# A change to a kernel

A Trainium2 kernel in Tile. Each change is traced through the code before it is run; then its result is given, and at the end why.

## The reference

~~~python
import numpy as np
def setup_inputs():
    batch, heads, seq, dim = 8, 12, 512, 64
    return {
        "Q": np.random.randn(batch, heads, seq, dim).astype(np.float32),
        "K": np.random.randn(batch, heads, seq, dim).astype(np.float32),
        "V": np.random.randn(batch, heads, seq, dim).astype(np.float32),
    }
def reference(Q: np.ndarray, K: np.ndarray, V: np.ndarray) -> np.ndarray:
    Q_feat = np.maximum(0, Q)
    K_feat = np.maximum(0, K)
    KV = np.einsum('bhkd,bhkv->bhdv', K_feat, V)
    K_sum = np.sum(K_feat, axis=2)
    numerator = np.einsum('bhqd,bhdv->bhqv', Q_feat, KV)
    denominator = np.einsum('bhqd,bhd->bhq', Q_feat, K_sum)
    return (numerator / (denominator[:, :, :, None] + 1e-10)).astype(np.float32)
import numpy as _np_drawn
_drawn = setup_inputs
def setup_inputs():
    _np_drawn.random.seed(103631162)
    return _drawn()
~~~

## The kernel

This version passes the check below.

~~~python
from concourse import mybir
import concourse.bass as bass
import concourse.tile as tile
def kernel_body(
    tc: tile.TileContext,
    Q: bass.AP,
    K: bass.AP,
    V: bass.AP,
    out: bass.AP,
):
    nc = tc.nc
    B, H, S, D = Q.shape
    assert D == 64
    P = 128
    D1, D4 = D + 1, D + 4
    R = S * 4 // P
    RQ = 2 * R
    U = RQ // 2
    NO = B * H // 8
    assert NO * 8 == B * H and R == 16
    RING = 6
    NOUT = 11
    RUNS = (1,) * 11
    HEAD = 5
    fp32 = mybir.dt.float32
    bf16 = mybir.dt.bfloat16
    Act = mybir.ActivationFunctionType
    Alu = mybir.AluOpType
    PE, PL, VE, AC, SP = nc.tensor, nc.gpsimd, nc.vector, nc.scalar, nc.sync
    def view(X):
        return X.rearrange("b h s d -> (b h s d)").rearrange("(n p f) -> n p f", p=P, f=RQ * D)
    Qr, Kr, Vr, Or = view(Q), view(K), view(V), view(out)
    def sb(name, shape, dt):
        return nc.alloc_sbuf_tensor(name, shape, dt)[:]
    handles = []
    def sems(*names):
        new = [nc.alloc_semaphore(n) for n in names]
        handles.extend(new)
        return new
    ident = sb("ident", [P, P], bf16)
    ident32 = sb("ident32", [P, P], fp32)
    mask_k = sb("mask_k", [P, 2], fp32)
    mask_v = sb("mask_v", [P, 2], fp32)
    mask_h = sb("mask_h", [P, 8, 2], fp32)
    k_all = sb("k_all", [P, RING, RQ, D], bf16)
    v_all = sb("v_all", [P, RING, RQ, D], bf16)
    q_all = sb("q_all", [P, RING + 1, U * P], bf16)
    o_sb = [sb(f"o_sb{i}", [P, RQ, D], fp32) for i in range(NOUT)]
    k8, v8 = o_sb[0], o_sb[1]
    q_sb = sb("q_sb", [P, U, P], bf16)
    qt_sb = sb("qt_sb", [P, U, P], bf16)
    kf = [sb(f"kf{i}", [P, R, 2, D], bf16) for i in range(2)]
    vo_all = sb("vo", [P, 2, R, 2, D4], bf16)
    vo = [vo_all[:, i] for i in range(2)]
    kvd = sb("kvd", [P, 8, 2 * D1], bf16)
    ot = sb("ot", [P, U, 8, 16], fp32)
    own = sb("own", [P, U, 8, 2], fp32)
    den = sb("den", [P, RQ], fp32)
    rec = [sb(f"rec{i}", [P, RQ], fp32) for i in range(2)]
    ps_kv = nc.alloc_psum_tensor("ps_kv", [P, 2, 512], fp32)[:]
    ps_q = [nc.alloc_psum_tensor(f"ps_q{i}", [P, 512], fp32)[:] for i in range(2)]
    ps_o = [nc.alloc_psum_tensor(f"ps_o{i}", [P, 1024], fp32)[:] for i in range(2)]
    ps_den = ps_q[1][:, 0:256].rearrange("p (u h c) -> p u h c", u=U, h=8)
    ID, STG, PR0, PR1, DEN, NRM0, NRM1, DV = sems(
        "id", "stg", "pr0", "pr1", "den", "nrm0", "nrm1", "dv")
    VC, KVD, OT = sems("vc", "kvd", "ot")
    CQ0, CQ1, CK0, CK1, CB0, CB1, CD, CO0, CO1 = sems(
        "cq0", "cq1", "ck0", "ck1", "cb0", "cb1", "cd", "co0", "co1")
    landed = {}
    ALL, LAST = sems("all", "last")
    stored = [sems(f"st{o}")[0] if o + NOUT < NO else ALL if o < NO - 2 else LAST for o in range(NO)]
    def land(name):
        landed[name], = sems(name)
        return landed[name]
    PE.addr_align(256, offset=0, max_nops=0)
    for eng, to, X, c in ((SP, k8, Kr, "k0"), (AC, v8, Vr, "v0")):
        d = eng.dma_start(out=to.rearrange("p r d -> p (r d)"), in_=X[0]).then_inc(land(c), 16)
        tc.no_tile_sem_insts.add(d.ins.name)
    tc.close()
    tc.compile()
    PL.addr_align(128, offset=112, max_nops=0)
    VE.addr_align(128, offset=120, max_nops=0)
    PL.dma_start(out=q_all[:, RING], in_=Qr[0], single_packet=True).then_inc(land("q0"), 16)
    run_of = {0: 0}
    def slot(o):
        return (o - 1) % RING if o > 0 else RING
    def load(o, n):
        last, to = o + n - 1 - RING, slot(o)
        for X, tile_, c, freed in ((Kr, k_all, "k", PR1), (Vr, v_all, "v", VC), (Qr, q_all, "q", None)):
            if last > 0 and freed:
                PL.wait_ge(freed, last + 1)
            t = tile_ if c == "q" else tile_.rearrange("p n r d -> p n (r d)")
            PL.dma_start(out=t[:, to:to + n], in_=X[o:o + n].rearrange("n p f -> p n f"),
                         single_packet=True).then_inc(land(f"{c}{o}"), 16)
        for i in range(o, o + n):
            run_of[i] = o
    def store(eng, o):
        eng.wait_ge(NRM1, o + 2)
        kw = {"single_packet": True} if eng is PL else {}
        eng.dma_start(out=Or[o], in_=o_sb[(o + 2) % NOUT].rearrange("p r d -> p (r d)"), **kw).then_inc(stored[o], 16)
    PL.memset(ident, 0.0).then_inc(ID, 1)
    PL.wait_ge(ID, 1)
    PL.affine_select(out=ident, in_=ident, compare_op=Alu.not_equal, fill=1.0, base=0,
                     pattern=[[-1, P]], channel_multiplier=1).then_inc(ID, 1)
    o, done = 1, 0
    for n in RUNS:
        while done < o + n - 1 - RING - HEAD + 1:
            store(PL, done)
            done += 1
        load(o, n)
        o += n
    assert o == NO
    for i in range(done, NO - 2):
        store(PL, i)
    for i in range(NO - 2, NO):
        store(SP, i)
    seen = set()
    def arrived(eng, c, o):
        s = landed[f"{c}{run_of[o]}"]
        if (eng.engine, s.num) not in seen:
            seen.add((eng.engine, s.num))
            eng.wait_ge(s, 16)
    def back(j):
        for v in range(8):
            t = PE.transpose(ps_o[j][:, P * v:P * v + P], ot[:, 8 * j + v].rearrange("p h c -> p (h c)"), ident32)
        t.then_inc((CB0, CB1)[j], 1)
    def into(i):
        PE.wait_ge(STG, i)
        for j in range(2):
            if j:
                PE.wait_ge(DEN, i)
            dst = ps_q[j].bitcast(bf16).rearrange("p (u f) -> p u f", u=U // 2)
            for u in range(U // 2):
                if j and u == U // 2 - 1:
                    PE.wait_ge(VC, i)
                t = PE.transpose(dst[:, u], q_sb[:, j * (U // 2) + u], ident)
            t.then_inc((CQ0, CQ1)[j], 1)
        for g in range(2):
            PE.wait_ge((PR0, PR1)[g], i)
            for r in range(R):
                for half in range(2):
                    rows = slice(64 * half, 64 * half + 64)
                    t = PE.matmul(ps_kv[:, half, 0:2 * (D + 2)].rearrange("p (t d) -> p t d", t=2),
                                  kf[g][rows, r].rearrange("p s d -> p (s d)"), vo[g][rows, r, :, 1:D4 - 1],
                                  start=(g == 0 and r == 0), stop=(g == 1 and r == R - 1), skip_group_check=True)
            t.then_inc((CK0, CK1)[g], 1)
    def turn(i):
        with PE.If(i < NO + 1):
            into(i)
        PE.wait_ge(OT, i)
        back(0)
        back(1)
        PE.wait_ge(KVD, i)
        for u in range(U):
            t = PE.matmul(ps_den[:, u], qt_sb[:, u], kvd[:, :, 0:2 * D1:2 * D1 - 1],
                          start=True, stop=True, skip_group_check=True)
        t.then_inc(CD, 1)
        q = qt_sb.rearrange("p u (h c) -> p u h c", h=8)
        for j in range(2):
            PE.wait_ge((NRM0, NRM1)[j], i)
            ps = ps_o[j].rearrange("p (h u c) -> p h u c", h=4, u=U)
            for h in range(4):
                t = PE.matmul(ps[:, h], kvd[:, 4 * j + h, 1:2 * D + 1], q[:, :, 4 * j + h, :],
                              start=True, stop=True, skip_group_check=True)
            t.then_inc((CO0, CO1)[j], 1)
    with PE.Fori(1, NO + 2) as i:
        turn(i)
    def v_rows(o, g):
        rows = slice(R * g, R * g + R)
        return v_all[:, slot(o), rows] if o > 0 else v8[:, rows]
    def k_rows(o, g):
        rows = slice(R * g, R * g + R)
        return k_all[:, slot(o), rows] if o > 0 else k8[:, rows]
    def v_scalar(o):
        arrived(AC, "v", o)
        if o == 0:
            AC.wait_ge(ID, 5)
        AC.activation(vo[0][:, :, 1, 2:D + 2], v_rows(o, 0), Act.Copy, scale=mask_v[:, 1:2]).then_inc(VC, 1)
    v_scalar(0)
    for o in range(NO):
        for j in range(2):
            AC.wait_ge((CQ0, CQ1)[j], o + 1)
            AC.activation(qt_sb[:, j * (U // 2):(j + 1) * (U // 2)],
                          ps_q[j].bitcast(bf16).rearrange("p (u f) -> p u f", u=U // 2), Act.Relu)
        AC.wait_ge(CK1, o + 1)
        for s in range(2):
            for c in range(2):
                t = AC.copy(
                    kvd[64 * c:64 * c + 64, s::2, c * D1:c * D1 + D1].rearrange("p (g t) d -> p g t d", t=2),
                    ps_kv[64 * s:64 * s + 64, :, 0:2 * (D + 2)].rearrange(
                        "p g (t d) -> p g t d", t=2)[:, :, :, c:c + D1])
        t.then_inc(KVD, 1)
        if o + 1 < NO:
            v_scalar(o + 1)
        for j in range(2):
            AC.wait_ge((CO0, CO1)[j], o + 1)
            t = AC.copy(ot[:, :, 4 * j:4 * j + 4],
                        ps_o[j].rearrange("p (h u c) -> p u h c", h=4, u=U))
        t.then_inc(OT, 1)
    AC.wait_ge(KVD, NO)
    AC.wait_ge(DEN, NO + 1)
    AC.sem_inc(KVD, 1)
    def prep(o, g):
        arrived(VE, "k", o)
        for s in range(2):
            VE.tensor_scalar(kf[g][:, :, s, :], k_rows(o, g), scalar1=0.0,
                             scalar2=mask_k[:, s:s + 1], op0=Alu.max, op1=Alu.mult)
        arrived(VE, "v", o)
        for t in range(1 + g):
            if t and o:
                VE.wait_ge(DV, 2 * o + DV0)
            x = VE.tensor_scalar(vo[g][:, :, t, 2:D + 2], v_rows(o, g), scalar1=mask_v[:, t:t + 1],
                                 scalar2=None, op0=Alu.mult)
        x.then_inc((PR0, PR1)[g], 1)
    def stage(o):
        arrived(VE, "q", o)
        VE.tensor_copy(q_sb.rearrange("p u f -> p (u f)"), q_all[:, slot(o)]).then_inc(STG, 1)
    def norm(o):
        dst = o_sb[(o + 2) % NOUT]
        if o >= NOUT:
            VE.wait_ge(stored[o - NOUT], 16)
        if o == NO - 1:
            VE.wait_ge(DV, 2 * o + 2 + DV0)
        if o == NOUT - 1:
            VE.wait_ge(VC, 1)
        for j in range(2):
            rs = slice(R * j, R * j + R)
            VE.wait_ge((CB0, CB1)[j], o + 2)
            VE.tensor_tensor(dst[:, rs], ps_o[j].rearrange("p (r d) -> p r d", d=D),
                             rec[o % 2][:, rs].unsqueeze(2).to_broadcast([P, R, D]),
                             op=Alu.mult).then_inc((NRM0, NRM1)[j], 1)
    def denominators(o):
        VE.wait_ge(CD, o + 1)
        VE.scalar_tensor_tensor(
            own.rearrange("p u h c -> p u (h c)"), ps_den.rearrange("p u h c -> p u (h c)"), 1e-10,
            mask_h.rearrange("p h c -> p (h c)").unsqueeze(1).to_broadcast([P, U, 16]),
            op0=Alu.add, op1=Alu.mult).then_inc(DEN, 1)
        VE.wait_ge(DEN, o + 2)
        VE.tensor_reduce(out=den.rearrange("p (u c) -> p u c", c=2), in_=own.rearrange("p u h c -> p u c h"),
                         op=Alu.add, axis=mybir.AxisListType.X).then_inc(DV, 1)
        VE.wait_ge(DV, 2 * o + 1 + DV0)
        VE.reciprocal(rec[o % 2], den).then_inc(DV, 1)
    VE.memset(kvd.rearrange("p h d -> p (h d)").bitcast(fp32), 0.0).then_inc(DEN, 1)
    VE.memset(ot.rearrange("p u h c -> p (u h c)"), 0.0).then_inc(OT, 1)
    VE.wait_ge(ID, 2)
    VE.tensor_copy(ident32, ident).then_inc(ID, 1)
    VE.wait_ge(ID, 3)
    VE.tensor_reduce(out=mask_v, in_=ident32.rearrange("p (a t b) -> p t a b", a=2, t=2),
                     op=Alu.add, axis=mybir.AxisListType.XY).then_inc(ID, 1)
    VE.tensor_reduce(out=mask_k, in_=ident32.rearrange("p (t s b) -> p s t b", t=4, s=2),
                     op=Alu.add, axis=mybir.AxisListType.XY).then_inc(NRM0, 1)
    VE.tensor_reduce(out=mask_h, in_=ident32.rearrange("p (h b) -> p h b", h=8).unsqueeze(2).to_broadcast([P, 8, 2, 16]),
                     op=Alu.add, axis=mybir.AxisListType.X).then_inc(NRM1, 1)
    VE.wait_ge(ID, 4)
    VE.tensor_copy(vo_all.rearrange("p g r t d -> p (g r) t d")[:, :, :, 1:D4 - 1][:, :, :, 0:D + 2:D1],
                   mask_v.unsqueeze(1).unsqueeze(3).to_broadcast([P, 2 * R, 2, 2])).then_inc(ID, 1)
    DV0 = 0
    VE.wait_ge(ID, 5)
    prep(0, 0)
    prep(0, 1)
    stage(0)
    for o in range(NO):
        if o + 1 < NO:
            VE.wait_ge(CK0, o + 1)
            prep(o + 1, 0)
            stage(o + 1)
        if o > 0:
            norm(o - 1)
        denominators(o)
        if o + 1 < NO:
            prep(o + 1, 1)
    norm(NO - 1)
    SP.wait_ge(CO1, NO + 1)
    SP.wait_ge(ALL, 16 * (NOUT - 2))
    SP.wait_ge(LAST, 32)
    used = sorted(s.num for s in handles)
    assert used == list(range(used[0], used[-1] + 1))
    SP.sem_clear(range(used[0], used[-1] + 1))
_INS = ['Q', 'K', 'V']
_OUTS = [((8, 12, 512, 64), 'float32')]
def kernel(**inputs):
    import numpy as _np
    import concourse.bacc as _bacc
    import concourse.tile as _tile
    from concourse import mybir as _mybir
    from concourse.bass_utils import run_bass_kernel_spmd as _run
    nc = _bacc.Bacc("TRN2", target_bir_lowering=False, num_devices=1)
    arrays, args = {}, []
    for name in _INS:
        a = _np.ascontiguousarray(inputs[name])
        if a.dtype.kind in "iu":
            a = a.astype(_np.int64)
        arrays[f"in_{name}_dram"] = a
        args.append(nc.dram_tensor(f"in_{name}_dram", a.shape, _mybir.dt.from_np(a.dtype), kind="ExternalInput").ap())
    for i, (shape, dtype) in enumerate(_OUTS):
        dt = _mybir.dt.from_np(_np.dtype(dtype))
        args.append(nc.dram_tensor(f"out_{i}_dram", shape, dt, kind="ExternalOutput").ap())
    with _tile.TileContext(nc) as tc:
        kernel_body(tc, *args)
    r = _run(nc, [arrays], core_ids=[0])
    got = tuple(r.results[0][f"out_{i}_dram"] for i in range(len(_OUTS)))
    return got[0]
~~~

## The check

Each version is built for the chip and then run in the instruction-level simulator with its race detector on. The run must end, and the outputs must be finite and agree with the reference within bounds. A version can fail by a data race, a semaphore race, a deadlock, NaN or inf, wrong values, a read of memory that it has not written, or a refusal by the build. The simulator fills memory that was never written with NaN and refuses most reads of bytes that still belong to an earlier tile. Tile gives a tile its slot at its first write; tiles of one tag take their slots in the order in which the code first writes them, while other ready work may be reordered; a deadlock over slots is found when the kernel is built.

## Change 1, to the kernel above

~~~diff
--- before.py
+++ after.py
@@ -61,13 +61,13 @@
     ps_q = [nc.alloc_psum_tensor(f"ps_q{i}", [P, 512], fp32)[:] for i in range(2)]
     ps_o = [nc.alloc_psum_tensor(f"ps_o{i}", [P, 1024], fp32)[:] for i in range(2)]
     ps_den = ps_q[1][:, 0:256].rearrange("p (u h c) -> p u h c", u=U, h=8)
+    ALL, LAST = sems("all", "last")
     ID, STG, PR0, PR1, DEN, NRM0, NRM1, DV = sems(
         "id", "stg", "pr0", "pr1", "den", "nrm0", "nrm1", "dv")
     VC, KVD, OT = sems("vc", "kvd", "ot")
     CQ0, CQ1, CK0, CK1, CB0, CB1, CD, CO0, CO1 = sems(
         "cq0", "cq1", "ck0", "ck1", "cb0", "cb1", "cd", "co0", "co1")
     landed = {}
-    ALL, LAST = sems("all", "last")
     stored = [sems(f"st{o}")[0] if o + NOUT < NO else ALL if o < NO - 2 else LAST for o in range(NO)]
     def land(name):
         landed[name], = sems(name)
@@ -271,11 +271,12 @@
             prep(o + 1, 1)
     norm(NO - 1)
     SP.wait_ge(CO1, NO + 1)
-    SP.wait_ge(ALL, 16 * (NOUT - 2))
-    SP.wait_ge(LAST, 32)
-    used = sorted(s.num for s in handles)
+    SP.wait_ge(ALL, 16 * (NOUT - 2) - 15)
+    used = sorted(s.num for s in handles if s.num not in (ALL.num, LAST.num))
     assert used == list(range(used[0], used[-1] + 1))
     SP.sem_clear(range(used[0], used[-1] + 1))
+    SP.wait_ge(ALL, 16 * (NOUT - 2)).then_inc(ALL, -16 * (NOUT - 2))
+    SP.wait_ge(LAST, 32).then_inc(LAST, -32)
 _INS = ['Q', 'K', 'V']
 _OUTS = [((8, 12, 512, 64), 'float32')]
 def kernel(**inputs):
~~~

### Trace

1. Hunks in order.
- Hunk 1: `ALL, LAST = sems("all", "last")` moves to the front of the allocations; it alters the semaphore numbers only.
- Hunk 2: SP's tail. The waits `ALL >= 16*(NOUT-2)` and `LAST >= 32` leave their place before `sem_clear`; `SP.wait_ge(ALL, 16 * (NOUT - 2) - 15)` takes it; `used` drops ALL and LAST; two full waits with negative `then_inc` follow the clear. Touched: ALL, LAST, every cleared semaphore. No buffer, bank or shape changes.

2. Numbers. B*H = 96, NO = 12, NOUT = 11, R = 16. `stored[o]`: o = 0 has 0+11 < 12, so `st0`; o = 1..9 take ALL; o = 10, 11 take LAST. Nine stores × 16 = 144 = 16*(11−2), and two × 16 = 32; both agree with the constants. The new wait is ALL >= 144 − 15 = 129.

3. Does the contiguity assert hold? ALL and LAST are now allocated first, then id…co1, st0, k0, v0, and later q0, k1, v1, q1 up to q11. The old assert shows the numbers are consecutive in one range; with the first two allocated left out, the rest remain one range at either direction of numbering. `assert used == list(range(...))` holds.

4. Who issues the ALL stores? In the RUNS loop, o + n − 1 − 6 − 5 + 1 = o − 10 with n = 1. For o = 1..10 this is ≤ 0; at o = 11 it is 1, so `store(PL, 0)` precedes `load(11, 1)`. Then `for i in range(done, NO - 2)` gives stores 1..9 on PL, each after `wait_ge(NRM1, o + 2)`, from o_sb[3]..o_sb[10] and o_sb[0] for o = 9. SP issues stores 10 and 11 after NRM1 >= 12 and 13.

5. What does 129 mean? The Trainium skill, "DMA: Bandwidth & Descriptors", states that on the GpSimd path all 16 engines each post a +1, and that only the full count says the data landed. Eight stores give at most 128, so 129 shows all nine were issued, hence PL has passed its last wait, `NRM1 >= 11`. That wait is not erased under PL by the clear. But 129 is no multiple of 16: it falls inside the ninth sixteen, and which engines' increments of which stores make it up differs from run to run. The same page warns of this for DMAs in flight that share one semaphore, and says to wait for multiples of 16. The wait can be met by different increments.

6. Is the clear ordered after every use of the cleared semaphores? SP waits NRM1 >= 13: the initial reduce gives 1, norm(o) gives o+2, norm(11) gives 13, VE's last instruction; VE's waits are behind it. `CO1 >= 13` is the last increment of PE's trip i = 13, after its waits on OT, KVD, NRM0, NRM1. That trip waits KVD >= 13: twelve from the loop plus `AC.sem_inc(KVD, 1)`, after AC's `DEN >= 13` wait. `st0` is met by `VE.wait_ge(stored[o - NOUT], 16)` in norm(11). PL's waits on PR1, VC and NRM1 are ordered before the clear only through ALL. On the chip 129 implies them, by step 5, but no single DMA's completion is named by that count, so this link rests on the ambiguous wait.

7. Do the decrements race? `SP.wait_ge(ALL, 144).then_inc(ALL, -144)` fires after all nine stores finish; ALL has no other waiter, since norm waits on `stored[0]` alone. LAST goes 32 → 0 in the same way. Both are outside the cleared range, so late DMA increments are not lost, and the outputs land before the end. Whether a wait may carry a negative `then_inc` of −144: the Trainium skill does not say; a refusal at build is a possibility that no printed line shows.

8. Can it hang? ALL reaches 129 and then 144 once NRM1 reaches 11, which comes before NRM1 = 13; nothing cleared is awaited afterwards by SP. Values are untouched: every load, matmul and store reads and writes as before.

9. Forecast. The one fault shown by the printed lines is the wait at 129 on ALL, a partial count over nine DMAs of 16 each, present on every schedule, with the clear depending on it. The negative increment is a lesser, unshown risk of refusal, met earlier if real. A pass would need the partial count accepted as ordering PL's last wait before the clear. A semaphore race at `SP.wait_ge(ALL, 16 * (NOUT - 2) - 15)` is expected.

Verdict before the run: it fails with a semaphore race (chance of passing: 22 in 100).

### Result

The version failed with a semaphore race.

~~~text
SemaphoreRace: SP (I-775) waits for semaphore $100 all >= 129, which can be met part-way through Pool (I-140) (incremented it to 16), Pool (I-142) (incremented it to 32), Pool (I-144) (incremented it to 48), Pool (I-146) (incremented it to 64), Pool (I-148) (incremented it to 80), Pool (I-150) (incremented it to 96), Pool (I-152) (incremented it to 112), Pool (I-154) (incremented it to 128), Pool (I-156) (incremented it to 144): on hardware the wait may pass before all of it has landed.
~~~

## Trying a fix

Step 5 of the trace found this fault: SP's I-775 waits for `all` at `16 * (NOUT - 2) - 15` = 129, between the 128 and 144 of the nine Pool stores I-140 to I-156. The repair must prove otherwise that PL has passed its last `NRM1` wait; one `ID` increment from PL does.

~~~diff
--- before.py
+++ after.py
@@ -113,4 +113,5 @@
     for i in range(done, NO - 2):
         store(PL, i)
+    PL.sem_inc(ID, 1)
     for i in range(NO - 2, NO):
         store(SP, i)
@@ -272,5 +273,5 @@
     norm(NO - 1)
     SP.wait_ge(CO1, NO + 1)
-    SP.wait_ge(ALL, 16 * (NOUT - 2) - 15)
+    SP.wait_ge(ID, 6)
     used = sorted(s.num for s in handles if s.num not in (ALL.num, LAST.num))
     assert used == list(range(used[0], used[-1] + 1))
~~~

`ID` gets two counts from PL and three from VE at setup, so the new one makes 6. It follows PL's last wait, `NRM1 >= 11`, which lies behind every earlier wait on `ID`. SP can then clear while stores are still landing; ALL and LAST are awaited only at 144 and 32. The remaining risk is the negative increments, which the build seems to accept but the run may not have reached, or the detector's view of the extra `ID` increment. Chance of passing: 80 in 100.

The patched version stopped with an error in the simulator.

~~~text
RuntimeError: Attempt to update semaphore #100 all but it's being used by a software dma
~~~

### A second try, on top of the first

The semaphore race at 129 is gone, and another fault that it hid now shows. The message names `all`, #100, and refuses an update of it because a software DMA uses it. PL issues stores 1 to 9 of `stored[o]` on ALL, so these are the software DMAs. The only engine instruction that updates ALL is SP's last but one line, `.then_inc(ALL, -16 * (NOUT - 2))`, an increment of -144, added by the change; the kernel before it reset ALL with `SP.sem_clear`. The repair must reset ALL by a clear, after its full wait for 144. LAST is raised by SP's stores 10 and 11 and is not in the message, but takes the same idiom, so one clear over both numbers serves. They are allocated by one call, hence adjacent. The early clear of the other semaphores stays.

~~~diff
--- before.py
+++ after.py
@@ -277,6 +277,7 @@
     assert used == list(range(used[0], used[-1] + 1))
     SP.sem_clear(range(used[0], used[-1] + 1))
-    SP.wait_ge(ALL, 16 * (NOUT - 2)).then_inc(ALL, -16 * (NOUT - 2))
-    SP.wait_ge(LAST, 32).then_inc(LAST, -32)
+    SP.wait_ge(ALL, 16 * (NOUT - 2))
+    SP.wait_ge(LAST, 32)
+    SP.sem_clear(range(min(ALL.num, LAST.num), max(ALL.num, LAST.num) + 1))
 _INS = ['Q', 'K', 'V']
 _OUTS = [((8, 12, 512, 64), 'float32')]
~~~

No engine increments or decrements ALL any more, and the clear is the operation that the passing kernel used on this same semaphore. Both waits ask for every increment, 9 × 16 = 144 and 2 × 16 = 32, so nothing is in flight when the pair is cleared. The first clear keeps its contiguous range and lies behind `ID >= 6`. What remains is a possible objection to the first clear while stores on ALL and LAST are still landing, which seems unlikely. Chance of passing: 88 in 100.

The patched version passed the check.

The run confirms that the early clear may follow `ID >= 6` and that a clear of `ALL` is accepted where the decrement was refused; the patched version was not run on a chip. The patch cures both faults. PL's progress now has its own count, and the first clear still precedes the full waits. Given up are both decrements. The one on `LAST` was never tested alone, so its replacement is not shown to be needed.

## Why change 1 failed

The rule for the first fault, from the Trainium skill, "DMA: Bandwidth & Descriptors": for a DMA issued from GpSimd, each of the 16 engines posts its own +1, so a count below the full total can be made up of parts of several DMAs. The kernel before the change waited only for full totals.

The rule for the second fault, from the simulator's refusal: an engine instruction may not update by an increment, here a negative one, a semaphore that software DMAs use. Before the change such a semaphore was reset only by `sem_clear`, which the simulator accepts.

By the code, only the checker objects to the wait at 129 (not run on a chip): nothing after it reads stored data, 129 exceeds 8 × 16 = 128 and so implies that the ninth store was issued, `ALL` is outside the cleared range, and the full wait still follows. That the wait may pass early has no consequence there. This holds for the wait alone; no run shows what a chip does with the decrement.

The trace in hindsight. Step 5 decided it: 144 − 15 = 129 lies inside the ninth sixteen. One sentence of step 6 is too wide: it says that PL's waits on PR1, VC and NRM1 are ordered before the clear only through `ALL`. PL's last waits on PR1 and VC stand in `load(11, 1)`, ahead of loads whose landing VE awaits in `prep(11, 0)` and `stage(11)`, so SP's wait `NRM1 >= 13` orders them too, and with them the wait of `store(PL, 0)`; only the NRM1 waits of stores 1 to 9 rest on `ALL` alone.

Step 7 asked whether the decrements race and whether the build takes a negative `then_inc`. The build took it, but the simulator refused the update of `ALL` once the first fault was gone, so this was a second fault. Step 9 called it a lesser risk that would be met earlier if real; it was real and was met later. The decrement of `LAST`, whose stores SP issues, was not reached by any run, and the patched version drops it too. Step 3 rested on unseen semaphore numbering; the assert held.

To carry over. When a change lowers a wait on a semaphore that several DMAs in flight increment by 16 each, compare the new value with the full total: a partial count names no DMA's completion. An order that needs only the issuing engine's progress takes an increment by that engine. At the kernel's end, as here, reset a semaphore that software DMAs use by a clear after its full wait, not by an engine's negative increment.
